# Latent-attention phase: alternating slots for the turned probabilities of the short sequence, with reordered per-unit work on the tensor, scalar and vector engines

A Trainium2 kernel in raw Bass, reviewed for correctness before it was run.

## The reference

~~~python
import math
import jax, jax.numpy as jnp
from jax import lax
import numpy as np
D_MODEL = 1024
BATCH = 1
SEQ = 512
DEPTH = 1
DEC_BATCH = 1
DEC_SEQ = 1024
PAST_LEN = 128
H_RET = 8
DK_RET = 64
DV_RET = 64
RET_CHUNK = 128
H_MLA = 4
MLA_Q_RANK = 256
MLA_KV_RANK = 128
MLA_NOPE = 128
MLA_ROPE = 64
MLA_V = 128
Q_BLOCK = 128
ROPE_BASE = 10000.0
D_MIX = H_RET * DV_RET + H_MLA * MLA_V
D_IN = 2 * H_RET * DK_RET + 2 * H_RET * DV_RET + MLA_Q_RANK + MLA_KV_RANK + MLA_ROPE
N_GROUPS = 4
EXPERTS_PER_GROUP = 8
N_EXPERTS = N_GROUPS * EXPERTS_PER_GROUP
TOP_K = 2
D_EXPERT = 512
MOE_BLOCK = 128
EPS = 1e-6
kernel_name = 'hymba_retnet_mla_hmoe_encoder'
def _rmsnorm(x, g):
    xf = x.astype(jnp.float32)
    y = xf * lax.rsqrt(jnp.mean(xf * xf, axis=-1, keepdims=True) + EPS)
    return (y * g.astype(jnp.float32)).astype(x.dtype)
def _rope_tables(seq, dim):
    inv = 1.0 / (ROPE_BASE ** (jnp.arange(0, dim, 2, dtype=jnp.float32) / dim))
    ang = jnp.arange(seq, dtype=jnp.float32)[:, None] * inv[None, :]
    return jnp.cos(ang), jnp.sin(ang)
def _apply_rope(x, cos, sin):
    half = x.shape[-1] // 2
    xf = x.astype(jnp.float32)
    x1, x2 = xf[..., :half], xf[..., half:]
    c = cos[None, :, None, :]
    s = sin[None, :, None, :]
    return jnp.concatenate([x1 * c - x2 * s, x2 * c + x1 * s], axis=-1).astype(x.dtype)
def _excl_scan(s_chunks, decay_c, reverse):
    def step(carry, s_n):
        return carry * decay_c[None, :, None, None] + s_n, carry
    _, out = lax.scan(step, jnp.zeros_like(s_chunks[0]), s_chunks, reverse=reverse)
    return out
def _retention_bidir(q, k, v, log_decay):
    B, S, H, dk = q.shape
    dv = v.shape[-1]
    C = RET_CHUNK
    N = S // C
    lg = -jnp.exp(log_decay.astype(jnp.float32))
    lf, lb = lg[0], lg[1]
    idx = jnp.arange(C, dtype=jnp.float32)
    diff = idx[:, None] - idx[None, :]
    d_f = jnp.where(diff >= 0, jnp.exp(lf[:, None, None] * jnp.maximum(diff, 0.0)), 0.0)
    d_b = jnp.where(diff < 0, jnp.exp(lb[:, None, None] * jnp.maximum(-diff, 0.0)), 0.0)
    dmat = d_f + d_b
    qc = q.reshape(B, N, C, H, dk)
    kc = k.reshape(B, N, C, H, dk)
    vc = v.reshape(B, N, C, H, dv)
    scores = jnp.einsum('bnihd,bnjhd->bnhij', qc, kc, preferred_element_type=jnp.float32) * dmat[None, None]
    intra = jnp.einsum('bnhij,bnjhe->bnihe', scores, vc.astype(jnp.float32))
    w_kf = jnp.exp(lf[None, :] * (C - 1 - idx)[:, None])
    w_kb = jnp.exp(lb[None, :] * idx[:, None])
    s_f = jnp.einsum('bnjhd,bnjhe->nbhde', kc * w_kf[None, None, :, :, None], vc.astype(jnp.float32))
    s_b = jnp.einsum('bnjhd,bnjhe->nbhde', kc * w_kb[None, None, :, :, None], vc.astype(jnp.float32))
    st_f = _excl_scan(s_f, jnp.exp(lf * C), reverse=False)
    st_b = _excl_scan(s_b, jnp.exp(lb * C), reverse=True)
    q_f = qc * jnp.exp(lf[None, :] * (idx + 1.0)[:, None])[None, None, :, :, None]
    q_b = qc * jnp.exp(lb[None, :] * (C - idx)[:, None])[None, None, :, :, None]
    inter = jnp.einsum('bnihd,nbhde->bnihe', q_f, st_f) + jnp.einsum('bnihd,nbhde->bnihe', q_b, st_b)
    return (intra + inter).reshape(B, S, H, dv)
def _mla_attention(qn, qr, kn, kr, v):
    B, S, H, dn = qn.shape
    dr = qr.shape[-1]
    dv = v.shape[-1]
    nq = S // Q_BLOCK
    scale = (dn + dr) ** -0.5
    qn_b = qn.reshape(B, nq, Q_BLOCK, H, dn).swapaxes(0, 1)
    qr_b = qr.reshape(B, nq, Q_BLOCK, H, dr).swapaxes(0, 1)
    def attend(args):
        qnb, qrb = args
        s = (jnp.einsum('bqhd,bkhd->bhqk', qnb, kn, preferred_element_type=jnp.float32)
             + jnp.einsum('bqhr,bkr->bhqk', qrb, kr, preferred_element_type=jnp.float32)) * scale
        p = jax.nn.softmax(s, axis=-1)
        return jnp.einsum('bhqk,bkhd->bqhd', p.astype(v.dtype), v)
    o = lax.map(attend, (qn_b, qr_b))
    return o.swapaxes(0, 1).reshape(B, S, H * dv)
def _hier_moe(h, w_rg, w_re, w_g, w_u, w_d):
    B, S, D = h.shape
    T = B * S
    xt = h.reshape(T, D)
    pg = jax.nn.softmax(jnp.einsum('td,dg->tg', xt, w_rg, preferred_element_type=jnp.float32), axis=-1)
    g_sel = jnp.argmax(pg, axis=-1)
    p_sel = jnp.take_along_axis(pg, g_sel[:, None], axis=1)
    le = jnp.einsum('td,de->te', xt, w_re, preferred_element_type=jnp.float32).reshape(T, N_GROUPS, EXPERTS_PER_GROUP)
    le_sel = jnp.take_along_axis(le, g_sel[:, None, None], axis=1)[:, 0]
    pe = jax.nn.softmax(le_sel, axis=-1)
    top_p, top_i = lax.top_k(pe, TOP_K)
    top_p = top_p / jnp.sum(top_p, axis=-1, keepdims=True)
    gate = p_sel * top_p
    eid = g_sel[:, None] * EXPERTS_PER_GROUP + top_i
    A = T * TOP_K
    flat_e = eid.reshape(A)
    flat_tok = jnp.repeat(jnp.arange(T, dtype=jnp.int32), TOP_K)
    flat_w = gate.reshape(A)
    order = jnp.argsort(flat_e)
    se = flat_e[order]
    counts = jnp.bincount(flat_e, length=N_EXPERTS)
    starts = jnp.cumsum(counts) - counts
    pcounts = (counts + MOE_BLOCK - 1) // MOE_BLOCK * MOE_BLOCK
    pends = jnp.cumsum(pcounts)
    pstarts = pends - pcounts
    dest = pstarts[se] + (jnp.arange(A, dtype=jnp.int32) - starts[se])
    P = (A + MOE_BLOCK - 1) // MOE_BLOCK * MOE_BLOCK + N_EXPERTS * MOE_BLOCK
    nb = P // MOE_BLOCK
    tok_sorted = flat_tok[order]
    x_pad = jnp.zeros((P, D), h.dtype).at[dest].set(xt[tok_sorted])
    blk_e = jnp.minimum(jnp.searchsorted(pends, jnp.arange(nb, dtype=pends.dtype) * MOE_BLOCK, side='right'), N_EXPERTS - 1)
    def expert_block(args):
        xb, e = args
        return (jax.nn.silu(xb @ w_g[e]) * (xb @ w_u[e])) @ w_d[e]
    y_pad = lax.map(expert_block, (x_pad.reshape(nb, MOE_BLOCK, D), blk_e)).reshape(P, D)
    contrib = (y_pad[dest] * flat_w[order][:, None]).astype(h.dtype)
    y = jnp.zeros((T, D), h.dtype).at[tok_sorted].add(contrib)
    return y.reshape(B, S, D)
def _layer(x, g_mix, w_in, ret_log_decay, ret_gn_g, mla_q_norm_g, w_q_up, mla_kv_norm_g, w_kv_up,
           w_out, g_ffn, w_router_group, w_router_expert, w_exp_gate, w_exp_up, w_exp_down):
    B, S, _ = x.shape
    h = _rmsnorm(x, g_mix)
    proj = jnp.einsum('bsd,de->bse', h, w_in)
    sizes = [H_RET * DK_RET, H_RET * DK_RET, H_RET * DV_RET, H_RET * DV_RET, MLA_Q_RANK, MLA_KV_RANK, MLA_ROPE]
    cuts = []
    acc = 0
    for sz in sizes[:-1]:
        acc += sz
        cuts.append(acc)
    rq, rk, rv, rg, cq, ckv, kr = jnp.split(proj, cuts, axis=-1)
    cos_r, sin_r = _rope_tables(S, DK_RET)
    q = _apply_rope(rq.reshape(B, S, H_RET, DK_RET), cos_r, sin_r)
    k = _apply_rope(rk.reshape(B, S, H_RET, DK_RET), cos_r, sin_r) * (DK_RET ** -0.5)
    v = rv.reshape(B, S, H_RET, DV_RET)
    ret = _retention_bidir(q, k, v, ret_log_decay)
    mu = jnp.mean(ret, axis=-1, keepdims=True)
    var = jnp.mean(jnp.square(ret - mu), axis=-1, keepdims=True)
    ret = ((ret - mu) * lax.rsqrt(var + EPS)).reshape(B, S, H_RET * DV_RET) * ret_gn_g.astype(jnp.float32)
    ret_out = (jax.nn.silu(rg.astype(jnp.float32)) * ret).astype(x.dtype)
    cos_m, sin_m = _rope_tables(S, MLA_ROPE)
    qh = jnp.einsum('bsr,re->bse', _rmsnorm(cq, mla_q_norm_g), w_q_up).reshape(B, S, H_MLA, MLA_NOPE + MLA_ROPE)
    qn = qh[..., :MLA_NOPE]
    qr = _apply_rope(qh[..., MLA_NOPE:], cos_m, sin_m)
    kvh = jnp.einsum('bsr,re->bse', _rmsnorm(ckv, mla_kv_norm_g), w_kv_up).reshape(B, S, H_MLA, MLA_NOPE + MLA_V)
    kn = kvh[..., :MLA_NOPE]
    vm = kvh[..., MLA_NOPE:]
    krr = _apply_rope(kr.reshape(B, S, 1, MLA_ROPE), cos_m, sin_m)[:, :, 0]
    mla_out = _mla_attention(qn, qr, kn, krr, vm)
    mix = jnp.concatenate([ret_out, mla_out], axis=-1)
    x = x + jnp.einsum('bse,ed->bsd', mix, w_out)
    x = x + _hier_moe(_rmsnorm(x, g_ffn), w_router_group, w_router_expert, w_exp_gate, w_exp_up, w_exp_down)
    return x
def setup_inputs(seed: int = 0) -> dict:
    key = jax.random.key(seed)
    ks = jax.random.split(key, 20)
    f32 = jnp.float32
    nrm = lambda k, shape, scale: jax.random.normal(k, shape, f32) * scale
    base_decay = -(5.0 + jnp.arange(H_RET, dtype=f32)) * math.log(2.0)
    return {
        'x_prompt': nrm(ks[0], (BATCH, SEQ, D_MODEL), 1.0),
        'x_sample': nrm(ks[1], (DEC_BATCH, DEC_SEQ, D_MODEL), 1.0),
        'g_mix': 1.0 + nrm(ks[2], (DEPTH, D_MODEL), 0.01),
        'w_in': nrm(ks[3], (DEPTH, D_MODEL, D_IN), D_MODEL ** -0.5),
        'ret_log_decay': base_decay[None, None, :] + nrm(ks[4], (DEPTH, 2, H_RET), 0.1),
        'ret_gn_g': 1.0 + nrm(ks[5], (DEPTH, H_RET * DV_RET), 0.01),
        'mla_q_norm_g': 1.0 + nrm(ks[6], (DEPTH, MLA_Q_RANK), 0.01),
        'w_q_up': nrm(ks[7], (DEPTH, MLA_Q_RANK, H_MLA * (MLA_NOPE + MLA_ROPE)), MLA_Q_RANK ** -0.5),
        'mla_kv_norm_g': 1.0 + nrm(ks[8], (DEPTH, MLA_KV_RANK), 0.01),
        'w_kv_up': nrm(ks[9], (DEPTH, MLA_KV_RANK, H_MLA * (MLA_NOPE + MLA_V)), MLA_KV_RANK ** -0.5),
        'w_out': nrm(ks[10], (DEPTH, D_MIX, D_MODEL), D_MIX ** -0.5),
        'g_ffn': 1.0 + nrm(ks[11], (DEPTH, D_MODEL), 0.01),
        'w_router_group': nrm(ks[12], (DEPTH, D_MODEL, N_GROUPS), D_MODEL ** -0.5),
        'w_router_expert': nrm(ks[13], (DEPTH, D_MODEL, N_EXPERTS), D_MODEL ** -0.5),
        'w_exp_gate': nrm(ks[14], (DEPTH, N_EXPERTS, D_MODEL, D_EXPERT), D_MODEL ** -0.5),
        'w_exp_up': nrm(ks[15], (DEPTH, N_EXPERTS, D_MODEL, D_EXPERT), D_MODEL ** -0.5),
        'w_exp_down': nrm(ks[16], (DEPTH, N_EXPERTS, D_EXPERT, D_MODEL), D_EXPERT ** -0.5),
        'g_final': 1.0 + nrm(ks[17], (D_MODEL,), 0.01),
    }
def reference(x_prompt, x_sample, g_mix, w_in, ret_log_decay, ret_gn_g, mla_q_norm_g, w_q_up,
              mla_kv_norm_g, w_kv_up, w_out, g_ffn, w_router_group, w_router_expert,
              w_exp_gate, w_exp_up, w_exp_down, g_final):
    def trunk(x):
        for l in range(DEPTH):
            x = _layer(x, g_mix[l], w_in[l], ret_log_decay[l], ret_gn_g[l], mla_q_norm_g[l], w_q_up[l],
                       mla_kv_norm_g[l], w_kv_up[l], w_out[l], g_ffn[l], w_router_group[l],
                       w_router_expert[l], w_exp_gate[l], w_exp_up[l], w_exp_down[l])
        return _rmsnorm(x, g_final)
    y_prompt = trunk(x_prompt)
    y_sample = trunk(x_sample)
    return (y_prompt, y_sample)
_drawn_inputs = setup_inputs
def setup_inputs(seed=0):
    import zlib
    import numpy as np
    out = dict(_drawn_inputs(seed))
    spreads = {}
    factors = {'g_mix': 3.03,
     'ret_gn_g': 5.763,
     'mla_q_norm_g': 8.0,
     'mla_kv_norm_g': 7.256,
     'g_ffn': 3.097,
     'g_final': 5.744}
    for name, (base, spread) in spreads.items():
        noise = np.random.default_rng([zlib.crc32(name.encode()), seed]).standard_normal(out[name].shape)
        drawn = base * np.exp(spread * noise) if base else spread * noise
        out[name] = __import__('jax').numpy.asarray(drawn.astype(out[name].dtype))
    for name, factor in factors.items():
        out[name] = (out[name] * factor).astype(out[name].dtype)
    return out
~~~

## The kernel before

This version passed the check below.

Parts that the change does not touch are left out, as marked.

~~~python
from contextlib import ExitStack
import numpy as np
import concourse.bass as bass
from concourse import mybir
F32 = mybir.dt.float32
F32R = mybir.dt.float32r
BF16 = mybir.dt.bfloat16
I32 = mybir.dt.int32
U32 = mybir.dt.uint32
ALU = mybir.AluOpType
ACT = mybir.ActivationFunctionType
AX = mybir.AxisListType
P = 128
D = 1024
KD = D // P
SEQS = ((0, 4), (4, 8))
TILES = 12
TOK = TILES * P
HR, DR = 8, 64
RW = HR * DR
HM, NOPE, ROPE, VD = 4, 128, 64, 128
QRANK, KVRANK = 256, 128
CW = QRANK + KVRANK + ROPE
D_IN = 4 * RW + CW
EPS = 1e-6
M_KT, M_V, M_CT = 0, 512, 1024
M_W = 1536
W_QN, W_KT, W_VT, W_QR, W_CAT = 0, 1024, 1536, 2048, 2560
class Steps:
# ... lines 30 to 40 left out
    def chain(self, ins):
        self.done(ins)
        self.settle()
def pairs(eng, tiles, body):
    for half in (0, 1):
        body(0, half, False)
# ... lines 47 to 64 left out
def phase_sem(nc, sems, name):
    sems.append(nc.alloc_semaphore(name))
    return sems[-1]
SPACE_WORDS = 36504
class Space:
    KEYS, WORK, Q_HI, Q_LO, VALUES = 0, 8192, 12288, 17920, 14336
    ST, PARTS, TABS, KV, TURNED_HI, TURNED_LO = 14336, 18944, 19968, 23040, 25088, 29184
    ROPE, IDENT, ABSORB, SMALL = 33280, 34816, 34944, 36480
# ... lines 73 to 82 left out
def phase_project(nc, block, sems, space, lat, x_all, x_turned_all, w_in, g_mix, g_q, g_kv, rope, ident_d, log_decay, gn_g, dist_d, index_d, span_d,
                  mid, mixT, w_cat):
    shared, absorb, ident = space.shared, space.absorb, space.ident
    with ExitStack() as ctx:
# ... lines 87 to 89 left out
        N = TILES
        NST = 6
        HW = DR // 2
# ... lines 93 to 138 left out
        V, K, Q, C, G = range(5)
        COLS = {Q: (0, RW), K: (RW, RW), V: (2 * RW, RW), G: (3 * RW, RW), C: (4 * RW, CW)}
        SLOT = {K: 2, V: 1, Q: 0, G: 2, C: 1}
# ... lines 142 to 175 left out
        TAIL = sum(1 for step in scan_steps if step[0] == N - 1)
# ... lines 177 to 181 left out
        def _(sp):
# ... lines 183 to 200 left out
            def load_kv(t):
# ... lines 202 to 204 left out
                else:
                    sp.wait_ge(s_o, t - 1)
                sp.dma_start(kv[:, t % 2, :], mid[t][:, 0:1024]).then_inc(s_kv[t % 2], 16)
            load_x(0)
# ... lines 209 to 226 left out
            for t in range(N):
                if t == 4:
                    sp.wait_ge(s_o, 3)
                    sp.dma_start(absorb, w_cat[:, 0:W_VT]).then_inc(lat.s_absorb, 16)
                if t + 2 < N:
# ... lines 232 to 244 left out
        def _(pool):
# ... lines 246 to 249 left out
            pool.dma_start(spans, span_d).then_inc(s_tabs, 16)
            pool.dma_start(index[:], index_d).then_inc(s_tabs, 16)
            pool.dma_start(rate[:].rearrange("p a h -> p (a h)"),
                           log_decay.rearrange("a h -> (a h)").partition_broadcast(P)).then_inc(s_tabs, 16)
# ... lines 254 to 292 left out
        def take_last(act):
            act.wait_ge(s_rt, N)
            act.wait_ge(s_rst, 16 * (N - 1))
            nc.scalar.copy(retT, pO[:]).then_inc(s_rtev, 1)
        def bank_of_turned(pe):
            pe.wait_ge(s_rtev, N - 1)
# ... lines 299 to 301 left out
        def _(pe):
# ... lines 303 to 341 left out
            def outputs(t):
# ... lines 343 to 350 left out
                for h in range(HR):
# ... lines 352 to 356 left out
                    for a in range(2):
                        ins = pe.matmul(out[a], qs[:, h, half[a]], st[t][:, h, :], start=False, stop=True)
                ins.then_inc(s_o, 1)
            def turn(t):
                pe.wait_ge(s_ret, t + 1)
# ... lines 362 to 437 left out
        def _(act):
            def hi_of_x(n):
# ... lines 440 to 442 left out
                elif n > N + 1:
                    act.wait_ge(s_pg, n - 1 - N)
                nc.scalar.copy(xT_hi[:, n % 2, :], x_turned).then_inc(s_hi, 1)
            def split_w(m):
                k, _, hi, _, raw = piece(m)
# ... lines 448 to 473 left out
            def take_keys(t):
                act.wait_ge(s_kt, t + 1)
                if t >= 2:
                    act.wait_ge(s_kvst[t % 2], 16 * (t // 2))
                nc.scalar.copy(kv[:, t % 2, 0:512], pT[:]).then_inc(s_ktev, 1)
            def take_own(t):
                act.wait_ge(s_own, t + 1)
# ... lines 481 to 501 left out
            def latent_norm(t):
# ... lines 503 to 511 left out
                nc.scalar.activation(croot[:, 1:2], cssq[:, 1:2], ACT.Sqrt, bias=eps[:, 0:1],
                                     scale=1.0 / KVRANK).then_inc(s_croot, 1)
            def take_turned(t):
                act.wait_ge(s_rt, t + 1)
                if t:
                    act.wait_ge(s_rst, 16 * t)
                else:
                    act.wait_ge(s_wlo, 5 * KD)
                nc.scalar.copy(retT, pT[:]).then_inc(s_rtev, 1)
            def take_queries(t, r):
                act.wait_ge(s_qt, 2 * t + r + 1)
                if t:
                    act.wait_ge(s_ps, t)
                    act.wait_ge(s_qs, 2 * t)
                nc.scalar.copy(qd[:, 4 * r:4 * r + 4, :].rearrange("p h i -> p (h i)"), pT[:]).then_inc(s_qd, 1)
            def square_out(t):
                act.wait_ge(s_o, t + 1)
                if t:
                    act.wait_ge(s_rt, t)
# ... lines 531 to 543 left out
            def take_latent(t):
                act.wait_ge(s_ct, t + 1)
                if t:
                    act.wait_ge(s_cst, 16 * t)
                nc.scalar.copy(ct[:], pT[:]).then_inc(s_ctev, 1)
            act.wait_ge(s_const, 32)
            act.wait_ge(s_eps, 1)
# ... lines 551 to 604 left out
        def _(dve):
# ... lines 606 to 705 left out
            def decayed(t, odd):
                dve.wait_ge(s_ps, t + 1)
                dve.wait_ge(s_wk, 2)
                if t:
                    dve.wait_ge(s_o, t)
                else:
                    dve.wait_ge(s_wlo, 5 * KD)
                nc.vector.tensor_tensor(sc[:, odd].rearrange("p a i -> p (a i)"), pP[odd][:],
                                        dmat[:, odd].rearrange("p a i -> p (a i)"), ALU.mult).then_inc(s_sc, 1)
            def weigh_queries(t, r):
                dve.wait_ge(s_qd, 2 * t + r + 1)
                if t:
                    dve.wait_ge(s_o, t)
                else:
                    dve.wait_ge(s_own, N)
# ... lines 721 to 775 left out
            for first, tiles in SEQS:
                nc.vector.memset(st[first][0:DR], 0.0)
                nc.vector.memset(st[first + tiles - 1][DR:P], 0.0).then_inc(s_zero, 1)
            dve.wait_ge(s_zero, 2)
            dve.wait_ge(s_tabs, 160)
# ... lines 781 to 827 left out
OUT_HI = ((15, 18), (16, 19), (11, 3), (0, 1), (2, 4), (14, 17), (26, 27), (10, 30))
OUT_LO = ((21, 24), (22, 25), (13, 8), (5, 6), (7, 9), (20, 23), (29, 28), (12, 31))
# ... lines 830 to 832 left out
SCALE = float(NOPE + ROPE) ** -0.5
class Latent:
# ... lines 835 to 854 left out
    def upper_absorb(self, act):
        act.wait_ge(self.s_absorb, 16)
        self.nc.scalar.copy(self.w_hi[:, 0:W_VT], self.absorb).then_inc(self.s_whi, 1)
    def upper_rest(self, act):
        act.wait_ge(self.s_w, 16)
# ... lines 860 to 874 left out
    def upper_tile(self, act, t):
# ... lines 876 to 878 left out
        self.nc.scalar.copy(self.cq_hi[:, :, cols], x3[:, 0:2, :])
        self.nc.scalar.copy(self.key_hi[:, :, cols], x3[:, 2:4, :]).then_inc(self.s_chi, 1)
    def lower_tile(self, pool, t):
        pool.wait_ge(self.s_chi, t + 1)
# ... lines 883 to 890 left out
def phase_latent(nc, block, sems, space, lat, w_out, mixT, turn_last, take_last, bank_of_turned, bank_of_outputs):
    with ExitStack() as ctx:
# ... lines 893 to 904 left out
        qr = [shared[:, 13312:16384].rearrange("p (h s) -> p h s", h=2),
              rounded("c_qr", Space.TABS, 2 * TOK).rearrange("p (h s) -> p h s", h=2)]
        pT3_hi, pT3_lo = (rounded(name, first, 4096).rearrange("p (k s) -> p k s", k=8)
                          for name, first in (("c_pT_hi", Space.TURNED_HI), ("c_pT_lo", Space.TURNED_LO)))
        rot_flat = words("c_rot", Space.KV, 2048)
        rot = rot_flat.rearrange("p (a t h d) -> p a t h d", a=2, t=2, h=HM)
        oT = [words("c_oT0", Space.KEYS + 4 * TOK + 1536, 512), words("c_oT1", Space.VALUES + 2 * TOK, 512)]
        nmax, total, share = (words(name, Space.SMALL + 8 * i, 2) for i, name in enumerate(("c_nmax", "c_total", "c_share")))
        part1, part2 = (absorb[:, i * 512:(i + 1) * 512].rearrange("p (t h d) -> p t h d", t=2, h=HM) for i in range(2))
        o_raw = [absorb[:, 0:1024], rot_flat[:, 0:1024]]
        p_sb = [work[:, i * 1024:(i + 1) * 1024] for i in range(2)]
# ... lines 916 to 927 left out
        s_f, s_fhi, s_flo = sem("f"), sem("fhi"), sem("flo")
        s_s, s_peak, s_exp, s_share, s_pn = sem("s"), sem("peak"), sem("exp"), sem("share"), sem("pn")
        s_pt, s_phi, s_plo = sem("pt"), sem("phi"), sem("plo")
        s_o, s_oev, s_ost = sem("o"), sem("oev"), [sem("ost0"), sem("ost1")]
        groups = [(0, h, 0) for h in range(HM)] + [(1, h, b) for h in range(HM) for b in (1, 2)]
        NG_ = len(groups)
        units = [(s, h, b, j) for s, h, b in groups for j in range(4)]
        NU = len(units)
        halves = [SEQS[s][1] // 4 for s, _, _, _ in units]
        done = [sum(halves[:u]) for u in range(NU + 1)]
        def banks(u):
            return [0, 1] if halves[u] == 2 else [u % 2]
        def bank_free(u, i):
            for v in range(u - 1, -1, -1):
                if banks(u)[i] in banks(v):
                    return done[v] + banks(v).index(banks(u)[i]) + 1
            return 0
        weighed = [sum(2 if s else 1 for s, _, _ in groups[:g]) for g in range(NG_ + 1)]
        def q_bank(g):
            return ps[g // 2][:, (g % 2) * 512:(g % 2 + 1) * 512] if g < HM else side[g - HM] if g < HM + 2 else pz[:]
        def v_bank(i):
            return side[0] if i == 1 else pz
        def r_bank(n):
            return (po[:], pz[:], side[0], side[1], side[0], side[1])[n]
        def turned(n, half):
            if n < 2:
                return pt[:, half * 512:(half + 1) * 512]
            return pz[:] if half == 0 else side[n % 2]
        @block.sync
        def _(sp):
            def load_out(i):
                if i < 2:
                    sp.wait_ge(s_rot, 6)
                    sp.wait_ge(s_a, 12)
                else:
                    sp.wait_ge(s_olo, i - 1)
                first = RW + i * P if i < HM else (i - HM) * P
                sp.dma_start(o_raw[i % 2], w_out[first:first + P, :]).then_inc(s_oraw[i % 2], 16)
            def keep_out(g):
# ... lines 967 to 1000 left out
        def _(pe):
# ... lines 1002 to 1079 left out
            def scores(u):
                s, h, b, j = units[u]
                g = u // 4
                first, tiles = SEQS[s]
                if u >= 2:
                    pe.wait_ge(s_exp, u - 1)
                pe.wait_ge(s_qlo, g + 2 if u == 17 else g + 1)
                pe.wait_ge(s_aev, 4 if s == 0 else 12)
                pe.wait_ge(s_clo, first + tiles)
                pe.wait_ge(s_zero, 1)
                q, qcols = slice(j * P, (j + 1) * P), slice(b * 512 + j * P, b * 512 + (j + 1) * P)
                for c in range(tiles // 4):
                    out = ps[u % 2][:, c * 512:(c + 1) * 512]
                    k = slice(first * P + c * 512, first * P + (c + 1) * 512)
                    three_passes(pe, out, q_hi[:, g % 4, q], q_lo[:, g % 4, q], key_hi[:, 0, k], key_lo[:, 0, k],
                                 True, False)
                    pe.matmul(out, qr[h // 2][:, h % 2, qcols], key_hi[:, 1, k], start=False, stop=False)
                    ins = pe.matmul(out, qr[h // 2][:, h % 2, qcols], key_lo[:, 1, k], start=False, stop=True)
                ins.then_inc(s_s, 1)
            def transposes(u, part):
                pe.wait_ge(s_pn, u + 1)
                for i, c in list(enumerate(banks(u)))[part]:
                    if bank_free(u, i):
                        pe.wait_ge(s_plo, bank_free(u, i))
                    else:
                        pe.wait_ge(s_aev, 4)
                    for k in range(4):
                        ins = pe.transpose(pt[:, c * 512 + k * P:c * 512 + (k + 1) * P],
                                           pn_sb[u % 2][:, (4 * i + k) * P:(4 * i + k + 1) * P], ident[:])
                    ins.then_inc(s_pt, 1)
            def weigh(g, part):
                s, h, b = groups[g]
                first, tiles = SEQS[s]
                pe.wait_ge(s_plo, done[4 * g + 4])
                if g:
                    pe.wait_ge(s_oev, g)
                else:
                    pe.wait_ge(s_turn, 1)
                pe.wait_ge(s_vlo, 1 if s == 0 else 3)
                for k in range(4 * part, 4 * part + 4):
                    ins = three_passes(pe, po[:], v_hi[:, first + k, :], v_lo[:, first + k, :],
                                       pT3_hi[:, k, :], pT3_lo[:, k, :], k == 0, k == tiles - 1)
                ins.then_inc(s_o, 1)
            def weigh_last(pair):
                first, tiles = SEQS[groups[NG_ - 1][0]]
                pe.wait_ge(s_plo, done[NU - 2 + 2 * pair])
                pe.wait_ge(s_oev, NG_ - 1)
                cols = slice(256 * pair, 256 * (pair + 1))
                for k in range(tiles):
                    ins = three_passes(pe, po[:, cols], v_hi[:, first + k, :], v_lo[:, first + k, :],
                                       pT3_hi[:, k, cols], pT3_lo[:, k, cols], k == 0, k == tiles - 1)
                ins.then_inc(s_o, 1)
            def prepare(u):
                if u in (0, 1):
                    rotary(u + 2)
                elif u in (3, 5, 7, 9):
                    turn((u + 1) // 2)
                elif u in (4, 6):
                    rotary(u // 2 + 2)
                elif u in (10, 11):
# ... lines 1140 to 1151 left out
            pe.wait_ge(s_wlo, 1)
            for h in range(HM):
                for k in range(2):
                    c0, n0 = (2 * h + k) * P, W_QN + h * 256 + k * P
# ... lines 1156 to 1161 left out
            bank_of_turned(pe)
            values(0)
            values(1)
            queries(0)
            rotary(1)
            queries(1)
            turn_last(pe)
            queries(2)
            queries(3)
            turn(0)
            turn(1)
            scores(0)
            scores(1)
            for u in range(NU):
                if u + 2 < NU:
                    scores(u + 2)
                if u % 4 == 0:
                    aside(u)
                if u >= 4 and u % 4 == 0:
                    weigh(u // 4 - 1, 0)
                transposes(u, slice(0, 1))
                if u > 4 * HM and u % 4 == 0:
                    aside(u + 1)
                    weigh(u // 4 - 1, 1)
                transposes(u, slice(1, 2))
                prepare(u)
                if u == NU - 2:
                    weigh_last(0)
            weigh_last(1)
        @block.scalar
        def _(act):
            def take_m(c):
                act.wait_ge(s_m, c + 1)
                nc.scalar.activation(m_hi[:, c * 512:(c + 1) * 512], pt[:, c * 512:(c + 1) * 512], ACT.Copy,
                                     scale=SCALE).then_inc(s_mhi, 1)
            def take_values(b):
                act.wait_ge(s_v, 2 * b + 1)
                nc.scalar.copy(v_hi[:, 4 * b:4 * b + 4, :].rearrange("p t d -> p (t d)"),
                               v_bank(2 * b)[:]).then_inc(s_vhi, 1)
            def take_queries(g):
                act.wait_ge(s_q, g + 1)
                if g >= 4:
                    act.wait_ge(s_s, 4 * (g - 3))
                nc.scalar.copy(q_hi[:, g % 4, :], q_bank(g)).then_inc(s_qhi, 1)
            def rot_hi(n):
                act.wait_ge(s_rot, n + 1)
                x = rot[:, n % 2, :, :, DR:2 * DR].rearrange("p t h d -> p (t h) d")
                nc.scalar.copy(rot[:, n % 2, :, :, 0:DR].rearrange("p t h d -> p (t h) d").bitcast(F32R),
                               x).then_inc(s_rhi, 1)
            def take_turned(n):
                for half in range(2):
                    act.wait_ge(s_a, 2 * n + half + 1)
                    nc.scalar.copy(qr[half][:, :, 2 * n * P:2 * (n + 1) * P],
                                   turned(n, half).rearrange("p (h i) -> p h i", h=2)).then_inc(s_aev, 1)
            def split_out(h):
                act.wait_ge(s_oraw[h % 2], 16 * (h // 2 + 1))
                if h:
                    act.wait_ge(s_f, 2 * h)
                else:
                    act.wait_ge(s_m, 2)
                nc.scalar.copy(w_hi[:, 0:1024], o_raw[h % 2]).then_inc(s_ohi, 1)
            def split_mix(k):
                act.wait_ge(s_oraw[k % 2], 16 * (k // 2 + 3))
                act.wait_ge(s_q, 11 if k == 0 else 12)
                if k >= 2:
                    act.wait_ge(s_f, 8)
                for c in range(2):
                    ins = nc.scalar.copy(out_piece(shared, OUT_HI, k, c), o_raw[k % 2][:, c * 512:(c + 1) * 512])
                ins.then_inc(s_ohi, 1)
            def take_fold(h, c):
                act.wait_ge(s_f, 2 * h + c + 1)
                act.wait_ge(s_rot, 6)
                act.wait_ge(s_s, (0, 0, 24, 32)[h])
                nc.scalar.copy(out_piece(shared, OUT_HI, HM + h, c), pz[:]).then_inc(s_fhi, 1)
            def expo(u):
                S = SEQS[units[u][0]][1] * P
                act.wait_ge(s_peak, u + 1)
                if u >= 2:
                    act.wait_ge(s_pn, u - 1)
                else:
                    act.wait_ge(s_wlo, 2)
                one = slice(u % 2, u % 2 + 1)
                nc.scalar.activation(p_sb[u % 2][:, 0:S], ps[u % 2][:, 0:S], ACT.Exp, bias=nmax[:, one],
                                     accum_out=total[:, one]).then_inc(s_exp, 1)
            def take_hi(u, part):
                g, j = u // 4, u % 4
                for i, c in list(enumerate(banks(u)))[part]:
                    act.wait_ge(s_pt, done[u] + i + 1)
                    if g:
                        act.wait_ge(s_o, weighed[g] - (1 if g > HM and i == 0 else 0))
                    nc.scalar.copy(pT3_hi[:, 4 * i:4 * i + 4, j * P:(j + 1) * P],
                                   pt[:, c * 512:(c + 1) * 512].rearrange("p (k i) -> p k i", k=4)
                                   ).then_inc(s_phi, 1)
            def take_out(g):
                act.wait_ge(s_o, weighed[g + 1])
                if g >= 2:
                    act.wait_ge(s_ost[g % 2], 16 * (g // 2))
                nc.scalar.copy(oT[g % 2], po[:]).then_inc(s_oev, 1)
            def prepare(u):
                if u == 0:
                    split_tile(8)
                elif u == 1:
                    split_tile(9)
                    rot_hi(2)
                elif u == 3:
                    rot_hi(3)
                    take_turned(2)
                elif u == 4:
                    split_tile(10)
                elif u == 5:
                    split_tile(11)
                    rot_hi(4)
                    take_turned(3)
                elif u == 7:
                    rot_hi(5)
                    take_turned(4)
                elif u == 9:
                    take_turned(5)
                elif u in (10, 11):
                    take_queries(u - 6)
                elif u in (12, 14):
                    take_values(u // 2 - 5)
                if u in (14, 22, 30, 38):
                    split_out(u // 8 - 1)
                elif u in (39, 42):
                    split_mix((39, 42).index(u))
            def aside(u):
                if u % 4 == 0 and 20 <= u <= 40:
                    take_queries(u // 4 + 1)
                elif u % 4 == 1 and 21 <= u <= 41:
                    take_fold((u - 17) // 8, (u - 17) // 4 % 2)
                elif u == 16:
                    take_fold(0, 0)
                elif u == 44:
                    take_fold(3, 1)
            def split_tile(t):
                lat.upper_tile(act, t)
            take_m(0)
            take_m(1)
            split_tile(2)
            split_tile(3)
            take_values(0)
            take_queries(0)
            rot_hi(0)
            take_queries(1)
            take_last(act)
            take_queries(2)
            take_queries(3)
            rot_hi(1)
            split_tile(4)
            split_tile(5)
            take_turned(0)
            take_turned(1)
            split_tile(6)
            split_tile(7)
            expo(0)
            for u in range(NU):
                if u + 1 < NU:
                    expo(u + 1)
                if u % 4 == 0:
                    aside(u)
                take_hi(u, slice(0, 1))
                if u > 4 * HM and u % 4 == 0:
                    aside(u + 1)
                if u >= 4 and u % 4 == 0:
                    take_out(u // 4 - 1)
                take_hi(u, slice(1, 2))
                prepare(u)
            split_mix(2)
            split_mix(3)
            take_out(NG_ - 1)
        @block.vector
        def _(dve):
            def take_m(c):
                cols = slice(c * 512, (c + 1) * 512)
                dve.wait_ge(s_mhi, c + 1)
                nc.vector.scalar_tensor_tensor(out=m_lo[:, cols], in0=pt[:, cols], scalar=SCALE,
                                               in1=m_hi[:, cols].bitcast(F32), op0=ALU.mult,
                                               op1=ALU.subtract).then_inc(s_mlo, 1)
            def take_values(b):
                dve.wait_ge(s_v, 2 * b + 2)
                nc.vector.tensor_copy(v_lo[:, 4 * b:4 * b + 4, :].rearrange("p t d -> p (t d)"),
                                      v_bank(2 * b + 1)[:]).then_inc(s_vlo, 1)
            def take_queries(g):
                dve.wait_ge(s_qhi, g + 1)
                nc.vector.tensor_tensor(q_lo[:, g % 4, :], q_bank(g), q_hi[:, g % 4, :].bitcast(F32),
                                        ALU.subtract).then_inc(s_qlo, 1)
            def rotate(n):
# ... lines 1350 to 1354 left out
                if n:
                    dve.wait_ge(s_rot, n)
                x4 = r_bank(n).rearrange("p (t h d) -> p t h d", t=2, h=HM)
                hw = DR // 2
                turn = angles[:, 2 * n:2 * n + 2]
                cos, sin = (turn[:, :, a, :].unsqueeze(2).broadcast_to([P, 2, HM, DR]) for a in range(2))
                nc.vector.tensor_tensor(part1, x4, cos, ALU.mult)
                nc.vector.tensor_tensor(part2[:, :, :, 0:hw], x4[:, :, :, hw:DR], sin[:, :, :, 0:hw], ALU.mult)
# ... lines 1363 to 1366 left out
            def rot_lo(n):
                dve.wait_ge(s_rhi, n + 1)
                hi, lo = (rot[:, n % 2, :, :, a * DR:(a + 1) * DR] for a in range(2))
                nc.vector.tensor_tensor(lo, lo, hi, ALU.subtract).then_inc(s_rlo, 1)
            def split_out(h):
                dve.wait_ge(s_ohi, h + 1)
                nc.vector.tensor_tensor(w_lo[:, 0:1024], o_raw[h % 2], w_hi[:, 0:1024].bitcast(F32),
                                        ALU.subtract).then_inc(s_olo, 1)
            def split_mix(k):
                dve.wait_ge(s_ohi, HM + k + 1)
                for c in range(2):
                    ins = nc.vector.tensor_tensor(out_piece(shared, OUT_LO, k, c), o_raw[k % 2][:, c * 512:(c + 1) * 512],
                                                  out_piece(shared, OUT_HI, k, c).bitcast(F32), ALU.subtract)
                ins.then_inc(s_olo, 1)
            def take_fold(h, c):
                dve.wait_ge(s_fhi, 2 * h + c + 1)
                nc.vector.tensor_tensor(out_piece(shared, OUT_LO, HM + h, c), pz[:],
                                        out_piece(shared, OUT_HI, HM + h, c).bitcast(F32), ALU.subtract).then_inc(s_flo, 1)
            def peak(u):
                S = SEQS[units[u][0]][1] * P
                dve.wait_ge(s_s, u + 1)
                nc.vector.tensor_reduce(nmax[:, u % 2:u % 2 + 1], ps[u % 2][:, 0:S], AX.X, ALU.max,
                                        negate=True).then_inc(s_peak, 1)
            def normalize(u):
                S = SEQS[units[u][0]][1] * P
                one = slice(u % 2, u % 2 + 1)
                dve.wait_ge(s_exp, u + 1)
                nc.vector.reciprocal(share[:, one], total[:, one]).then_inc(s_share, 1)
                dve.wait_ge(s_share, u + 1)
                if u >= 2:
                    dve.wait_ge(s_pt, done[u - 1])
                nc.vector.tensor_scalar(pn_sb[u % 2][:, 0:S], p_sb[u % 2][:, 0:S], share[:, one], None,
                                        ALU.mult).then_inc(s_pn, 1)
            def take_lo(u):
                j = u % 4
                if u == 4 * HM:
                    dve.wait_ge(lat.s_rst, 16 * TILES)
                for i, c in enumerate(banks(u)):
                    dve.wait_ge(s_phi, done[u] + i + 1)
                    nc.vector.tensor_tensor(pT3_lo[:, 4 * i:4 * i + 4, j * P:(j + 1) * P],
                                            pt[:, c * 512:(c + 1) * 512].rearrange("p (k i) -> p k i", k=4),
                                            pT3_hi[:, 4 * i:4 * i + 4, j * P:(j + 1) * P].bitcast(F32),
                                            ALU.subtract).then_inc(s_plo, 1)
            def prepare(u):
                if u == 1:
                    rotate(2)
                elif u == 2:
                    rot_lo(2)
                elif u == 3:
                    rotate(3)
                elif u == 4:
                    rot_lo(3)
                elif u == 5:
                    rotate(4)
                elif u == 6:
                    rot_lo(4)
                elif u == 7:
                    rotate(5)
                elif u == 8:
                    rot_lo(5)
                elif u in (10, 11):
                    take_queries(u - 6)
                elif u in (13, 15):
                    take_values(u // 2 - 5)
                elif u % 4 == 0 and 20 <= u <= 40:
                    take_queries(u // 4 + 1)
                if u % 4 == 0 and 16 <= u <= 44:
                    take_fold((u - 16) // 8, (u - 16) // 4 % 2)
                if u in (14, 22, 30, 38):
                    split_out(u // 8 - 1)
                elif u in (39, 42):
                    split_mix((39, 42).index(u))
            take_m(0)
            take_m(1)
            rotate(0)
            take_values(0)
            take_queries(0)
            rot_lo(0)
            take_queries(1)
            rotate(1)
            take_queries(2)
            take_queries(3)
            rot_lo(1)
            dve.wait_ge(lat.s_cst, 16 * TILES)
            peak(0)
            peak(1)
            for u in range(NU):
                normalize(u)
                if u:
                    take_lo(u - 1)
                if u + 2 < NU:
                    peak(u + 2)
                prepare(u)
            take_lo(NU - 1)
            split_mix(2)
            split_mix(3)
NE, NG, EPG = 32, 4, 8
FE = 512
ROWS = TILES * P
MORE = 2 * ROWS // (P + 1)
AHEAD = 5
EARLY = 3
NBLK = NE + MORE + AHEAD
NEVER = 1.0e30
NOWHERE = 1 << 20
def raw_span(j):
    return slice(2048 * (j % 2), 2048 * (j % 2 + 1))
KB = 1024
SHARED_WORDS, SPLIT_WORDS, PLAIN_WORDS = 16384, 11264, 25536
class Map:
    def __init__(self, arena, start):
        self.arena, self.next = arena, start
    def at(self, shape, dt, offset):
        count = 1
        for n in shape[1:]:
# ... lines 1482 to 1491 left out
    def add(self, shape, dt=F32):
# ... lines 1493 to 1496 left out
        self.next += (count * (2 if dt == BF16 else 4) + 31) // 32 * 32
        return self.at(shape, dt, offset)
class Experts:
    def __init__(self, shared, split, plain, even_lo, odd_gate, odd_rest, x_late, sem):
# ... lines 1501 to 1507 left out
        place = Map(plain, 84 * KB)
        self.raw = [[place.at([P, 4096], F32, 16 * m * KB) for m in range(3)],
                    [odd_gate, odd_rest[:, 0:4096], odd_rest[:, 4096:8192]]]
        self.y_sb = [place.at([P, D], F32, (48 + 4 * i) * KB) for i in range(2)]
        self.xg = [place.at([P, D], F32, (56 + 4 * i) * KB) for i in range(2)]
        self.act_g, self.h_sb = place.at([P, FE], F32, 80 * KB), place.at([P, FE], F32, 82 * KB)
# ... lines 1514 to 1535 left out
    def upper(self, eng, m, r, half):
        eng.wait_ge(self.s_raw[half][m], 16 * (r + 1))
        eng.wait_ge(self.used(m), 2 * r + half)
        eng.copy(self.w_hi[m], self.raw[half][m][:, 0:4096]).then_inc(self.s_whi[m], 1)
    def lower(self, eng, m, r, half):
        eng.wait_ge(self.s_whi[m], 2 * r + half + 1)
        eng.tensor_tensor(self.w_lo[half][m], self.raw[half][m][:, 0:4096], self.w_hi[m].bitcast(F32),
                          ALU.subtract).then_inc(self.s_wlo[m], 1)
def phase_mix(nc, block, sems, shared, split, plain, acc, ex, mixT, x_all, g_ffn, w_rg, w_re, ident_d, route_d, blocks_d, x_mid,
              h_rows, table, s_tick, s_tock, w_exp):
    with ExitStack() as ctx:
# ... lines 1547 to 1732 left out
        def _(act):
            def split(t, r, half):
                act.wait_ge(s_in[half], 16 * (r + 1))
                act.wait_ge(s_po, t - 1 if not isinstance(t, int) else max(0, t - 1))
                nc.scalar.copy(mT_hi[:, half, :], mx[:, half, :]).then_inc(s_mhi, 1)
            split(0, 0, 0)
            split(1, 0, 1)
            act.wait_ge(s_init, 1)
            def take_turned(t):
                for b in range(2):
                    act.wait_ge(s_ht, 2 * t + b + 1)
                    act.wait_ge(s_r, t)
                    nc.scalar.copy(hT[:, b * 512:(b + 1) * 512], pt[:, b * 512:(b + 1) * 512]).then_inc(s_htev, 1)
            def tile(r, half, last):
                t = 2 * r + half
# ... lines 1748 to 1884 left out
def phase_experts(nc, block, sems, split, plain, acc, ex, w_exp, h_rows, table, s_tick, x_mid, g_final, out, s_normed, count_blocks,
                  enter_last, entered):
    KF = FE // P
    with ExitStack() as ctx:
# ... lines 1889 to 1977 left out
        def _(pool):
            x_rows = x_mid.rearrange("t p n -> (t p) n")
            by_place = table.rearrange("(r x) a -> r (x a)", x=NE)
            def gather_rows(half, index):
                pool.indirect_dma_start(out=xg[half][:], out_offset=None, in_=h_rows,
                                        in_offset=bass.IndirectOffsetOnAxis(ap=index, axis=0),
                                        bounds_check=ROWS - 1, oob_is_err=False).then_inc(s_xg[half], 16)
            def add_rows(n, half, index):
                pool.wait_ge(s_ya, n + 1)
                pool.wait_ge(s_yd, n + 1)
# ... lines 1988 to 2144 left out
        def _(act):
            def split(j, r, half):
                ex.upper(nc.scalar, j, r, half)
            def rows_hi(n):
                for b in range(2):
                    act.wait_ge(s_xt, 2 * n + b + 1)
                    nc.scalar.copy(xT_hi[:, b * 512:(b + 1) * 512], px[:, b * 512:(b + 1) * 512]).then_inc(s_xhi, 1)
            def take_y(n, r, half):
                act.wait_ge(s_y, n + 1)
# ... lines 2154 to 2157 left out
            def late(r, half, first):
# ... lines 2159 to 2161 left out
                if not first:
                    act.wait_ge(s_y, n)
                nc.scalar.copy(hT_hi[:], ph[:]).then_inc(s_hhi, 1)
            def step(r, half, final):
                n = 2 * r + half
# ... lines 2167 to 2192 left out
            for i, t in enumerate(order):
                if i == EARLY:
                    act.wait_ge(s_ht, 2 * last + 2)
                    nc.scalar.copy(hT_whole[:], ph[:]).then_inc(s_hhi, 1)
                    take_y(2 * last, last, 0)
                act.wait_ge(s_xmid[t // 2], 16)
# ... lines 2199 to 2307 left out
WEIGHTS = {"g_mix": "g_mix", "w_in": "w_in", "log_decay": "ret_log_decay", "gn_g": "ret_gn_g",
# ... lines 2309 to 2317 left out
def build(nc, d, out):
    def scratch(name, shape, dt=F32):
        return nc.dram_tensor("s_" + name, shape, dt, kind="Internal").ap()
# ... lines 2321 to 2325 left out
    with ExitStack() as ctx:
        s_tick, s_tock = (ctx.enter_context(nc.semaphore(n)) for n in ("tick", "tock"))
        shared_base = (nc.sbuf_base + 31) // 32 * 32
        shared = ctx.enter_context(nc.sbuf_tensor("shared", [P, SHARED_WORDS], F32R))
        with ExitStack() as first:
            sems = phase_sems(nc, first)
            base = (nc.sbuf_base + 31) // 32 * 32
            first.enter_context(nc.sbuf_tensor("space", [P, SPACE_WORDS + 16], F32))
            space = Space(nc, base, shared, first.enter_context(nc.psum_tensor("pa", [P, 4096], F32)))
# ... lines 2335 to 2343 left out
        split = ctx.enter_context(nc.sbuf_tensor("split", [P, SPLIT_WORDS], F32R))
        plain_base = (nc.sbuf_base + 31) // 32 * 32
        plain = ctx.enter_context(nc.sbuf_tensor("plain", [P, PLAIN_WORDS], F32))
# ... lines 2347 to 2351 left out
        acc = ctx.enter_context(nc.psum_tensor("acc", [P, 4096], F32))
# ... lines 2353 to 2358 left out
def kernel(**inputs):
# ... lines 2360 to 2368 left out
    d = {name[3:]: nc.dram_tensor(name, a.shape, mybir.dt.from_np(a.dtype), kind="ExternalInput").ap()
         for name, a in arrays.items()}
    out = nc.dram_tensor("out", (TILES, P, D), F32, kind="ExternalOutput").ap()
# ... lines 2372 to 2377 left out
~~~

## The change

The four groups of the short sequence fill only half of `pT3_hi` and `pT3_lo`, so the change gives even groups k-slots 0–3 and odd groups slots 4–7. The scalar engine then need not wait for the previous group's weighting before it evacuates the next group's transposes, and the tensor engine can issue `weigh` after the transposes of the unit. Rotary, query and value work moves ahead of the transposes. The splits of `w_out` move to group boundaries between the two bank halves, where the engines would otherwise wait on one another.

~~~diff
--- before.py
+++ after.py
@@ -942,8 +942,12 @@
                 if banks(u)[i] in banks(v):
                     return done[v] + banks(v).index(banks(u)[i]) + 1
             return 0
         weighed = [sum(2 if s else 1 for s, _, _ in groups[:g]) for g in range(NG_ + 1)]
+        def slot(g, i):
+            return 4 * (g % 2) if g < HM else 4 * i
+        def slot_read(g):
+            return weighed[g - 1] if 2 <= g < HM else weighed[g] if g >= HM else 0
         def q_bank(g):
             return ps[g // 2][:, (g % 2) * 512:(g % 2 + 1) * 512] if g < HM else side[g - HM] if g < HM + 2 else pz[:]
         def v_bank(i):
             return side[0] if i == 1 else pz
@@ -1108,8 +1112,9 @@
                                            pn_sb[u % 2][:, (4 * i + k) * P:(4 * i + k + 1) * P], ident[:])
                     ins.then_inc(s_pt, 1)
             def weigh(g, part):
                 s, h, b = groups[g]
+                at = slot(g, 0)
                 first, tiles = SEQS[s]
                 pe.wait_ge(s_plo, done[4 * g + 4])
                 if g:
                     pe.wait_ge(s_oev, g)
@@ -1117,9 +1122,9 @@
                     pe.wait_ge(s_turn, 1)
                 pe.wait_ge(s_vlo, 1 if s == 0 else 3)
                 for k in range(4 * part, 4 * part + 4):
                     ins = three_passes(pe, po[:], v_hi[:, first + k, :], v_lo[:, first + k, :],
-                                       pT3_hi[:, k, :], pT3_lo[:, k, :], k == 0, k == tiles - 1)
+                                       pT3_hi[:, at + k, :], pT3_lo[:, at + k, :], k == 0, k == tiles - 1)
                 ins.then_inc(s_o, 1)
             def weigh_last(pair):
                 first, tiles = SEQS[groups[NG_ - 1][0]]
                 pe.wait_ge(s_plo, done[NU - 2 + 2 * pair])
@@ -1176,16 +1181,18 @@
                 if u + 2 < NU:
                     scores(u + 2)
                 if u % 4 == 0:
                     aside(u)
-                if u >= 4 and u % 4 == 0:
+                if u > 4 * HM and u % 4 == 0:
                     weigh(u // 4 - 1, 0)
+                prepare(u)
                 transposes(u, slice(0, 1))
                 if u > 4 * HM and u % 4 == 0:
                     aside(u + 1)
                     weigh(u // 4 - 1, 1)
                 transposes(u, slice(1, 2))
-                prepare(u)
+                if 4 <= u <= 4 * HM and u % 4 == 0:
+                    weigh(u // 4 - 1, 0)
                 if u == NU - 2:
                     weigh_last(0)
             weigh_last(1)
         @block.scalar
@@ -1246,11 +1253,12 @@
             def take_hi(u, part):
                 g, j = u // 4, u % 4
                 for i, c in list(enumerate(banks(u)))[part]:
                     act.wait_ge(s_pt, done[u] + i + 1)
-                    if g:
-                        act.wait_ge(s_o, weighed[g] - (1 if g > HM and i == 0 else 0))
-                    nc.scalar.copy(pT3_hi[:, 4 * i:4 * i + 4, j * P:(j + 1) * P],
+                    if slot_read(g):
+                        act.wait_ge(s_o, slot_read(g) - (1 if g > HM and i == 0 else 0))
+                    at = slot(g, i)
+                    nc.scalar.copy(pT3_hi[:, at:at + 4, j * P:(j + 1) * P],
                                    pt[:, c * 512:(c + 1) * 512].rearrange("p (k i) -> p k i", k=4)
                                    ).then_inc(s_phi, 1)
             def take_out(g):
                 act.wait_ge(s_o, weighed[g + 1])
@@ -1263,29 +1271,34 @@
                 elif u == 1:
                     split_tile(9)
                     rot_hi(2)
                 elif u == 3:
+                    take_turned(2)
                     rot_hi(3)
-                    take_turned(2)
                 elif u == 4:
                     split_tile(10)
                 elif u == 5:
+                    take_turned(3)
                     split_tile(11)
                     rot_hi(4)
-                    take_turned(3)
                 elif u == 7:
+                    take_turned(4)
                     rot_hi(5)
-                    take_turned(4)
                 elif u == 9:
                     take_turned(5)
                 elif u in (10, 11):
                     take_queries(u - 6)
                 elif u in (12, 14):
                     take_values(u // 2 - 5)
-                if u in (14, 22, 30, 38):
+                if u == 14:
+                    split_out(0)
+                elif u == NU - 2:
+                    split_mix(2)
+            def between(u):
+                if u in (20, 28, 36):
                     split_out(u // 8 - 1)
-                elif u in (39, 42):
-                    split_mix((39, 42).index(u))
+                elif u in (40, 44):
+                    split_mix(u // 4 - 10)
             def aside(u):
                 if u % 4 == 0 and 20 <= u <= 40:
                     take_queries(u // 4 + 1)
                 elif u % 4 == 1 and 21 <= u <= 41:
@@ -1322,13 +1335,13 @@
                     aside(u)
                 take_hi(u, slice(0, 1))
                 if u > 4 * HM and u % 4 == 0:
                     aside(u + 1)
+                    between(u)
                 if u >= 4 and u % 4 == 0:
                     take_out(u // 4 - 1)
                 take_hi(u, slice(1, 2))
                 prepare(u)
-            split_mix(2)
             split_mix(3)
             take_out(NG_ - 1)
         @block.vector
         def _(dve):
@@ -1401,13 +1414,21 @@
                 j = u % 4
                 if u == 4 * HM:
                     dve.wait_ge(lat.s_rst, 16 * TILES)
                 for i, c in enumerate(banks(u)):
+                    if i:
+                        between(u)
                     dve.wait_ge(s_phi, done[u] + i + 1)
-                    nc.vector.tensor_tensor(pT3_lo[:, 4 * i:4 * i + 4, j * P:(j + 1) * P],
+                    at = slot(u // 4, i)
+                    nc.vector.tensor_tensor(pT3_lo[:, at:at + 4, j * P:(j + 1) * P],
                                             pt[:, c * 512:(c + 1) * 512].rearrange("p (k i) -> p k i", k=4),
-                                            pT3_hi[:, 4 * i:4 * i + 4, j * P:(j + 1) * P].bitcast(F32),
+                                            pT3_hi[:, at:at + 4, j * P:(j + 1) * P].bitcast(F32),
                                             ALU.subtract).then_inc(s_plo, 1)
+            def between(u):
+                if u in (20, 28, 36):
+                    split_out(u // 8 - 1)
+                elif u in (40, 44):
+                    split_mix(u // 4 - 10)
             def prepare(u):
                 if u == 1:
                     rotate(2)
                 elif u == 2:
@@ -1431,12 +1452,10 @@
                 elif u % 4 == 0 and 20 <= u <= 40:
                     take_queries(u // 4 + 1)
                 if u % 4 == 0 and 16 <= u <= 44:
                     take_fold((u - 16) // 8, (u - 16) // 4 % 2)
-                if u in (14, 22, 30, 38):
-                    split_out(u // 8 - 1)
-                elif u in (39, 42):
-                    split_mix((39, 42).index(u))
+                if u == 14:
+                    split_out(0)
             take_m(0)
             take_m(1)
             rotate(0)
             take_values(0)
@@ -1456,10 +1475,10 @@
                     take_lo(u - 1)
                 if u + 2 < NU:
                     peak(u + 2)
                 prepare(u)
+            split_mix(2)
             take_lo(NU - 1)
-            split_mix(2)
             split_mix(3)
 NE, NG, EPG = 32, 4, 8
 FE = 512
 ROWS = TILES * P
~~~

## The check

The check is the build for the chip, then a run in the instruction-level simulator with its race detector on. The run must end, and the outputs must be finite and agree with the reference within bounds. The ways it can end:

A. it passes
B. a data race: two accesses to the same memory (SBUF, PSUM or DRAM) that nothing orders, a PSUM bank conflict among them
C. a semaphore race: a wait that different increments can meet, or an increment or clear that is not ordered with a wait and can change what the wait sees
D. deadlock or hang: instructions wait on each other for ever, whether the build finds the cycle, the simulator stops, or the run times out
E. NaN or inf turns up in an output or on the way
F. wrong values: finite, but they differ from the reference by more than the check allows
G. a read of memory that was never written or still holds another tile's data, or an access out of bounds
H. the build refuses the kernel: no space, an operand or instruction that the hardware rules do not allow, or a check of the builder such as low-precision accumulation
I. the chip stops the program with an error

## The review, before the run

**Counts.** There are 12 groups and 48 units. `done[u]` is u up to 16, then 16+2(u-16). `weighed` is 0,1,2,3,4,6,8,…,20.

**Slot reuse inside the phase: safe.**
- Group 2 rewrites slots 0–3 after `weighed[1]`=1, which is weigh(0).
- Group 3 rewrites slots 4–7 after `weighed[2]`=2, which is weigh(1).
- Group 4 waits for 4, so both halves are read.
- From group 5 on, the old minus-one rule for i==0 still matches weigh(g-1,0).
- The vector write to `pT3_lo` follows `s_phi`, so it inherits these waits.
- `weigh` reads `at + k` with the same `slot`. For groups 4 and up, `at` is 0 and k runs 0–7.

**Deadlock: none found.**
- At unit 16 the PE issues transposes(16), then weigh(3). take_hi(16) needs `s_o`≥4, and weigh(3) needs only `s_plo`≥16, `s_oev`≥3 and `s_vlo`≥1, all earlier work.
- At unit 4, take_out(0) follows take_hi(4), and weigh(0) follows transposes(4).
- turn(2) at PE unit 3 needs rot_lo(2), from vector unit 2. rotary(4) at unit 4 needs take_turned(2), from scalar unit 3. turn(3) at unit 5 and queries at 10 and 11 chain the same way.
- At unit 20, `between` on the scalar engine needs `s_f`≥2. The PE issues fold(0,1) after transposes(20, part 0), and nothing there waits on vector unit 21.

**Splits of `w_out`: safe as shown.** Both engines keep the order out 0–3, mix 0–3, so `s_ohi` and `s_olo` counts hold. split_mix(0) and (1) move later. split_mix(2) moves to unit 46 but still waits for `s_q`≥12 and `s_f`≥8. The omitted SP sequence is a small unknown; plausible placements of `load_out` remain satisfiable.

**Semaphores and PSUM.** Each changed counter still has one incrementing engine. `bank_free` still orders reuse of `pt`, and `s_oev` orders reuse of `po`.

**Numerics.** Operands, start and stop flags and order of accumulation are the same.

**Least trusted: first use of slots 4–7.** Before the change, units 0–15 wrote only slots 0–3, and slots 4–7 were first written at unit 16. That is exactly where `take_lo` has `if u == 4 * HM: dve.wait_ge(lat.s_rst, 16 * TILES)`.

`s_rst` counts the DMA stores of `retT`. The last `retT` is produced inside this phase by `take_last`, and its store then reads SBUF asynchronously. The only memory that take_lo(16) newly writes is `pT3_lo[:, 4:8]`, words 31232–33280 of the space. So the wait implies that `retT` lies there; its definition is omitted, so this is an inference. Had it lain in slots 0–3, the accepted version would already have raced at take_lo(0).

Now `slot(1, 0)` is 4, so take_lo(4) through take_lo(7) write slots 4–7 while the wait still stands at unit 16. `slot_read(1)` is 0, so take_hi(4) adds no wait.

Other orderings do not cover this. `dve.wait_ge(lat.s_cst, 16 * TILES)` covers the `ct` stores, a different semaphore. The chain `s_rtev` → SP → DMA orders the start of the store, not its completion. The Trainium skill's DMA page says only the full completion increment establishes that a transfer has landed.

The vector write and the DMA read of `retT` are therefore unordered. The store probably finishes in time, so values would likely be right, but a race detector that follows semaphores should report it. The wait needed to move to the first write of the upper slots, u == HM.

The upper half of `pT3_hi` is also used earlier. No DMA guard on it existed before, and engine-side users are ordered through `s_pt`.

Chances: A 14%, B 74%, C 2%, D 5%, E 1%, F 2%, G 1%, H 1%, I 0%.

Forecast: B

## The result

The version failed with a data race.

~~~text
RaceCondition: Single-core race (core 0)
WRITE(c_pT_lo_5056) without proper synchronization with prior op READ(a_late5_87) that updates c_rst to 192, but this WRITE only waited on c_rst >= 176. The prior op is SDMA packets on SWDGE queue 0 (qPoolDynamic) engines 0,1,2,3,4,5,6,7,8,9,10,11,12,13,14,15 (#45 on engine 0).
Prior Instruction I-466 :  PL DMACopy wait:S[a_rtev]>=12 out=[dt.float32@s_mixT_set+1441792:[[1024, 128], [1, 512]]] in=[dt.float32@a_late5_87_set:[[512, 128], [1, 512]]] queue=qPoolDynamic mode=Copy oob_is_err=True cce_op=AluOpType.bypass single_packet=False ant_dge_precooked=False  update:S[c_rst]+=16
Current Instruction I-7676 : DVE TensorTensor wait:S[c_phi]>=5 out=[dt.float32r@c_pT_lo_5056_set+2048:[[4096, 128], [512, 4], [1, 128]]] in=[dt.float32@pa_set+2048:[[4096, 128], [1, 512]], dt.float32@c_pT_hi_5055_set+2048:[[4096, 128], [512, 4], [1, 128]]] op=AluOpType.subtract  update:S[c_plo]++1
~~~

## The repair

A later version passed the same check. Against the failing version:

~~~diff
--- before.py
+++ after.py
@@ -1406,19 +1406,19 @@
                 dve.wait_ge(s_exp, u + 1)
                 nc.vector.reciprocal(share[:, one], total[:, one]).then_inc(s_share, 1)
                 dve.wait_ge(s_share, u + 1)
                 if u >= 2:
                     dve.wait_ge(s_pt, done[u - 1])
                 nc.vector.tensor_scalar(pn_sb[u % 2][:, 0:S], p_sb[u % 2][:, 0:S], share[:, one], None,
                                         ALU.mult).then_inc(s_pn, 1)
             def take_lo(u):
                 j = u % 4
-                if u == 4 * HM:
+                if u == 4:
                     dve.wait_ge(lat.s_rst, 16 * TILES)
                 for i, c in enumerate(banks(u)):
                     if i:
                         between(u)
                     dve.wait_ge(s_phi, done[u] + i + 1)
                     at = slot(u // 4, i)
                     nc.vector.tensor_tensor(pT3_lo[:, at:at + 4, j * P:(j + 1) * P],
                                             pt[:, c * 512:(c + 1) * 512].rearrange("p (k i) -> p k i", k=4),
                                             pT3_hi[:, at:at + 4, j * P:(j + 1) * P].bitcast(F32),
~~~

## Why

**The fault.** `take_lo` writes `pT3_lo` on the vector engine. Its only guard against the last store of `retT` is `if u == 4 * HM: dve.wait_ge(lat.s_rst, 16 * TILES)`, which is unit 16. In the earlier version that was the right place. Units 0 to 15 have one bank each, so `4 * i` was 0 and they wrote only slots 0–3. Slots 4–7 were first written at unit 16, which has two banks.

The change adds `return 4 * (g % 2) if g < HM else 4 * i`. Group 1, units 4 to 7, now writes slots 4–7. The first write to the upper half moved from unit 16 to unit 4, and the guard stayed at unit 16.

**The tool's message.** The numbers identify the write.
- It waits for `c_phi` ≥ 5, and `done[u] + i + 1` is 4 + 0 + 1 at u = 4.
- Its output starts at element 2048 of `c_pT_lo`. A slot is 512 columns, so this is slot 4, column 0, which is `slot(1, 0)` with j = 0.
- The write is therefore the one in `take_lo(4)`, called on trip u = 5 of the vector loop.

The other party is a DMA on the Pool queue that reads a 512-word tile, `a_late5_87`, into `s_mixT`. It waits for `a_rtev` ≥ 12 and brings `c_rst` to 192, which is 16 × 12. This is the twelfth store of `retT`, the one that follows `take_last`.

The message says the write was ordered only after `c_rst` ≥ 176. The write's own wait is on `c_phi`. The figure matches `act.wait_ge(s_rst, 16 * (N - 1))` in `take_last`, since 16 × 11 = 176. The scalar engine makes that wait before its unit loop, and the vector engine would inherit it through `s_phi`. It covers the first eleven stores and not the twelfth. The `s_cst` wait before the vector loop is on another counter.

`slot_read(1)` is 0, so `take_hi(4)` adds no wait that could help. `s_o` counts weighings on the tensor engine, not stores of `retT`.

**The repair.** Its one changed line, `if u == 4:`, puts the same wait before the first write to slots 4–7. All later vector writes follow it in program order, unit 16 included. The repaired version passed the check.

This cures the fault. At 192 the last store has finished, so its source may be overwritten. No deadlock came with it.

The repair leaves the rest of the change as it was: the moved `weigh`, `prepare`, `between` and the splits of `w_out`. None of them caused this failure. `pT3_hi` got no guard, and the passing run reported no race on it.

**Not settled.** The definition of `retT` is not printed, so the exact overlapping words are not known. The earlier pass, with slots 0–3 written unguarded from unit 0, fits a tile that touches `pT3_lo` only in its upper half. No run shows wrong values from this race.

## On a chip

It could do harm: if the store were still reading when `take_lo(4)` wrote, residuals of the probabilities would go to `mixT` in place of part of the last tile's retention output. The code puts much work between `take_last`, which the store waits for, and that write, so the store would probably finish first, but nothing enforces it; the Trainium skill's page "DMA: Bandwidth & Descriptors" takes only the full completion count as proof that a transfer is done. No run on a chip is shown.

## The review in hindsight

The review forecast B and named the cause. The deciding step was "First use of slots 4–7". It asked what the guard at `u == 4 * HM` protected, and inferred from the only memory that `take_lo` newly writes at unit 16 that `retT` lies under the upper half of `pT3_lo`. It then saw that `slot(1, 0)` is 4, so `take_lo(4)` comes ahead of the guard. The message reports that write. The cure it named, the wait at `u == HM`, is numerically the repair, since `HM` is 4.

One real flaw: "The chain `s_rtev` → SP → DMA" states an issuing engine that no printed line gives. The message shows the Pool queue. The argument does not depend on it.

It also did not use `act.wait_ge(s_rst, 16 * (N - 1))` in `take_last`, which is printed. That line shows that the wait the vector engine can inherit stops at 176, one store short of 192, and it would have made the case firmer.

## What to carry to other kernels

When a change makes a loop touch part of a buffer on an earlier trip, find every wait tied to a fixed trip number and ask which bytes it protects. Such a wait belongs before the first touch of those bytes and has to move with it. For memory that was the source of a DMA, compare the wait's count with that of the last transfer: here a wait for 176 out of 192 covered every store but the one that mattered.
